# A change to a kernel

A Trainium2 kernel in raw Bass. Each change is traced through the code before it is run; then its result is given, and at the end why.

## The inputs

From the reference program:

~~~python
D_MODEL = 1024
BATCH = 1
SEQ = 256
DEPTH = 2
N_MEM = 256
A_HEADS = 4
A_QK_DIM = 64
A_V_DIM = 2 * A_QK_DIM
A_QK_COLS = A_HEADS * 2 * A_QK_DIM
A_WIDTH = A_HEADS * A_V_DIM
POOL_WINDOWS = (2, 4, 8, 16)
POOL_GROUPS = len(POOL_WINDOWS)
POOL_GROUP_DIM = (D_MODEL // 2) // POOL_GROUPS
POOL_WIDTH = POOL_GROUPS * POOL_GROUP_DIM
EVEN_IN = 2 * A_QK_COLS + A_WIDTH + POOL_WIDTH
EVEN_MIX = A_WIDTH + POOL_WIDTH
CONV_WIDTH = 3
CONV_DIM = D_MODEL
X_HEADS = 4
X_HEAD_DIM = D_MODEL // X_HEADS
D_FF = 4 * D_MODEL
REL_BUCKETS = 32
REL_MAX_EXACT = REL_BUCKETS // 2
REL_MAX_DIST = 128
Q_BLOCK = 128
N_EVEN = (DEPTH + 1) // 2
N_ODD = DEPTH // 2
EPS = 1e-6
DEPTH_2 = 1
FOX_HEADS = 8
FOX_HEAD_DIM = 64
FOX_WIDTH = FOX_HEADS * FOX_HEAD_DIM
RET_HEADS = 4
RET_HEAD_DIM = 128
RET_WIDTH = RET_HEADS * RET_HEAD_DIM
MIX_WIDTH = FOX_WIDTH + RET_WIDTH
D_FF_2 = 4 * D_MODEL
RET_CHUNK = 128
ROPE_BASE = 10000.0
N_MOD = 6
IN_COLS = 4 * FOX_WIDTH + FOX_HEADS + 4 * RET_WIDTH
def setup_inputs(seed=0):
    out = dict(first_inputs(seed))
    for name, value in second_inputs(seed + 1).items():
        if name != "x":
            out[name + "_2"] = value
    return out
def setup_inputs(seed=0):
    import zlib
    import numpy as np
    out = dict(_drawn_inputs(seed))
    spreads = {}
    factors = {'mem_norm_g': 8.0,
     'norm_xattn_g': 8.0,
     'final_norm_g': 2.728,
     'lambda_q1': 8.0,
     'subln_g': 4.621,
     'q_norm_gain_2': 8.0,
     'k_norm_gain_2': 8.0,
     'fox_out_gain_2': 30.102,
     'ret_out_gain_2': 27.244}
    for name, (base, spread) in spreads.items():
        noise = np.random.default_rng([zlib.crc32(name.encode()), seed]).standard_normal(out[name].shape)
        drawn = base * np.exp(spread * noise) if base else spread * noise
        out[name] = __import__('jax').numpy.asarray(drawn.astype(out[name].dtype))
    for name, factor in factors.items():
        out[name] = (out[name] * factor).astype(out[name].dtype)
    return out
~~~

## The kernel

This version passes the check below. Parts that the changes do not touch are left out, as marked.

~~~python
from contextlib import ExitStack
import math
import numpy as np
import concourse.bass as bass
from concourse import mybir
F32 = mybir.dt.float32
F32R = mybir.dt.float32r
BF16 = mybir.dt.bfloat16
ALU = mybir.AluOpType
ACT = mybir.ActivationFunctionType
AX_X = mybir.AxisListType.X
P = 128
D = 1024
S = 256
T = S // P
KC = D // P
NB = 512
HC = KC // 2
HALF = HC * NB
RING = 4
# ... lines 21 to 64 left out
UNIT = {}
# ... lines 66 to 68 left out
    UNIT[_name] = len(UNITS)
# ... lines 70 to 75 left out
ORDER = []
# ... lines 77 to 84 left out
POS = {half: p for p, half in enumerate(ORDER)}
# ... lines 86 to 90 left out
class Signal:
    def __init__(self, sem, labels):
        self.sem = sem
# ... lines 94 to 96 left out
    def at(self, label):
        return self.sem, self.value[label]
    def up(self, label):
        assert self.order[self.raised] == label, (self.order[self.raised], label)
        self.raised += 1
        return self.sem, 1
def constants():
# ... lines 104 to 126 left out
    decay = np.where(diff[:, None, :] >= 0,
# ... lines 128 to 141 left out
def program(nc, ctx, d, out):
    def sb(name, shape, dt=F32):
        return ctx.enter_context(nc.sbuf_tensor(name, shape, dt))
    def sem(name):
        return ctx.enter_context(nc.semaphore(name))
    def signal(name, labels):
        return Signal(sem(name), labels)
    raw = sb("raw", [P, RING, HC, NB])
    hi = sb("hi", [P, RING, HC, NB], F32R)
    lo = sb("lo", [P, RING, HC, NB], F32R)
    xt = sb("xt", [P, KC, 2, S], F32R)
    xt_hi, xt_lo = xt[:, :, 0, :], xt[:, :, 1, :]
    yt_hi = sb("yt_hi", [P, KC, S], F32R)
    yt_lo = sb("yt_lo", [P, KC, S], F32R)
    with nc.sbuf_tensor("mt", [P, KC, 2, S], F32R) as mt:
# ... lines 157 to 162 left out
    ident = sb("ident", [P, P])
# ... lines 164 to 175 left out
    lam = sb("lam", [P, 8])
# ... lines 177 to 181 left out
    gain_col, q_scale = sb("gain_col", [P, KC]), sb("q_scale", [P, T])
    ps = ctx.enter_context(nc.psum_tensor("ps", [P, 8, NB], F32))
# ... lines 184 to 191 left out
    def cut(ap, a):
        return ap.rearrange("p (a b) -> p a b", a=a)
# ... lines 194 to 199 left out
    kv_k, kv_v = w(5120, KC, S), w(7168, T, D)
# ... lines 201 to 203 left out
    gain, gain_rows = w(9216, D), w(9216, P)[0:KC]
    pool_t, a_t = w(10240, 4, S), w(10240, 2, 4, P)
    bucket_m, rel, bias_row = w(10368, 384), w(10752, 4), w(10756, 384)
    diff_o, diff_sq = w(0, 4, S), w(1024, 4, S)
    cq_t, p_t = w(0, KC, S), w(2048, 2, 4, P)
# ... lines 209 to 233 left out
    rq_t, rk_t, rv_nat = w(5120, 4, S), w(6144, 4, S), w(7168, T, NB)
    ret_p, decay_m = w(2048, 4, S + P), w(1024, 4, S)
    gate_m_row, scale_f_row, shift_f_row, gate_f_row = w(0, D), w(10240, D), w(4096, D), w(7168, D)
    gated = w(5120, 2 * T, NB)
    mod_dram = nc.dram_tensor("mod_rows", (48, P), F32, kind="Internal").ap()
    def mod_row(n):
        return bass.AP(tensor=mod_dram.tensor, offset=n * D, ap=[[0, P], [1, D]])
# ... lines 241 to 253 stand in the diff
    bias_stored, out_stored = sem("bias_stored"), sem("out_stored")
    stat_tiles = [(n, t) for n in STATS for t in range(T)]
    norm_tiles = [(n, t) for n in NORMS for t in range(T)]
    EARLY = [("mix0", t) for t in range(T)] + [("mem", t) for t in range(T)]
    SQ_ORDER = []
    for _n in STATS:
        if _n not in ("final", "mix2"):
            SQ_ORDER += [(_n, t, b) for t in range(T) for b in range(2)]
    ROOT_ORDER = [(n, t) for n, t, b in SQ_ORDER if b == 1]
    squares = signal("squares_summed", SQ_ORDER)
    mean_done = signal("mean_done", [x for x in ROOT_ORDER if x[0] != "mlp2"])
# ... lines 265 to 271 stand in the diff
    set_up = sem("constants_set")
    bias_masked = signal("bias_masked", [0, 1])
    pool_y_ready = signal("pool_y_ready", [0, 1])
    YT = [("pool", 0), ("pool", 1), ("diff", 0), ("diff", 1), ("conv", 0), ("conv", 1)]
    yt_ready = signal("yt_ready", YT)
    yt_hi_ready = signal("yt_hi_ready", YT[0:4] + [("x0", hd) for hd in range(4)] + YT[4:6]
                         + [("x1", hd) for hd in range(4)]
# ... lines 279 to 281 left out
    GROUPS = [(name, g) for name in ("d", "x0", "x1") for g in range(4)]
# ... lines 283 to 305 left out
    mod_turned, mod_stored = signal("mod_turned", [0, 1]), sem("mod_stored")
# ... lines 307 to 334 left out
    fill_count = [0] * 8
    def fill(label):
        return fills[label][1]
    def read(label):
        n, _, k = fills[label]
        return freed[n], k
    def free(label):
# ... lines 342 to 349 stand in the diff
    for _u in range(NU):
        name = NAME[_u]
        if (name in ("q0", "q1")
                or (name == "conv" and (_u - UNIT["conv"]) % 3 == 0)
                or (name in ("mlp0", "mlp1", "mlp2") and (_u - UNIT[name]) % 4 < 2
                    and (int(name[3]), (_u - UNIT[name]) // 4, (_u - UNIT[name]) % 4) not in BY_TILE)):
            MERGED.append(_u)
# ... lines 357 to 361 left out
    def _(pe):
        XT, YT_, MT = (xt_hi, xt_lo, xt), (yt_hi, yt_lo), (mt_hi, mt_lo, mt)
        def claim(n, label):
            if claims[n]:
                pe.wait_ge(freed[n], claims[n])
            claims[n] += 1
            fills[label] = (n, None, claims[n])
            return ps[:, n, :]
        def filled_by(mm, label):
            n, _, k = fills[label]
            fill_count[n] += 1
            fills[label] = (n, (filled[n], fill_count[n]), k)
            mm.then_inc(filled[n], 1)
        def used(mm, u, b, label=None):
            p = POS[(u, b)]
            mm.then_inc(half_used, 1)
            if label is not None:
                n, _, k = fills[label]
                fills[label] = (n, (half_used, p + 1), k)
        def need(u, b):
            pe.wait_ge(lo_ready, split_count(POS[(u, b)]))
# ... lines 383 to 385 left out
        def unit_w(u, x, banks, waits=((), ()), hooks={}):
            for b in range(2):
                slot = POS[(u, b)] % RING
                for j in range(4):
# ... lines 390 to 394 left out
                    if b == 0 and j % 2 == 0:
                        claim(banks[j // 2], ("u", u, j // 2))
                    o = ps[:, banks[j // 2], (j % 2) * S:(j % 2 + 1) * S]
                    for k in range(HC):
                        c = b * HC + k
                        for n, (xs, ws) in enumerate(((x[0], hi), (x[0], lo), (x[1], hi))):
                            mm = pe.matmul(o, ws[:, slot, k, j * P:(j + 1) * P], xs[:, c, :],
                                           start=(c == 0 and n == 0 and j % 2 == 0),
                                           stop=(c == KC - 1 and n == 2), skip_group_check=True)
                    if b == 1 and j == 1:
                        filled_by(mm, ("u", u, 0))
                used(mm, u, b, ("u", u, 1) if b else None)
        def unit_m(u, x, banks, waits=((), ()), hooks={}):
            for b in range(2):
                slot = POS[(u, b)] % RING
                for j in range(4):
# ... lines 411 to 415 left out
                    if b == 0:
                        claim(banks[j], ("u", u, j))
# ... lines 418 to 428 left out
        def tile_half(u, b, x, t, n, first, last, hooks={}, key=None, lower=None):
            slot = POS[(u, b)] % RING
            for k in range(HC):
                if key + (k,) in hooks:
                    hooks[key + (k,)]()
                c = b * HC + k
                for i, (xs, ws) in enumerate(((x[0], hi), (x[0], lo), (x[1], hi))):
                    if lower is not None and k == 0 and i == 2:
                        pe.wait_ge(*lower)
                    mm = pe.matmul(ps[:, n, :], xs[:, c, t * P:(t + 1) * P], ws[:, slot, k, :],
                                   start=(first and k == 0 and i == 0), stop=(last and k == HC - 1 and i == 2),
                                   skip_group_check=True)
            return mm
# ... lines 442 to 458 left out
        def pair(u, waits=((), ()), hooks={}, first=True, last=True):
# ... lines 460 to 469 left out
            for t in range(T):
                for n in range(2):
# ... lines 472 to 476 left out
                    mm = tile_half(u + n, 1, YT_, t, 2 * t + n, False, last, hooks, (1, n, t))
                    if last:
                        fills["u", u + n, t] = (2 * t + n, None, claims[2 * t + n])
                    if t == 0 and last:
                        filled_by(mm, ("u", u + n, t))
                    if t == 1:
                        used(mm, u + n, 1, ("u", u + n, t) if last else None)
        def transposes(n, t):
            pe.wait_ge(*normed.at((n, t)))
            for j in range(2):
                o = claim(turn_bank(t, j), (n, t, j))
                for k in range(HC):
                    c = j * HC + k
                    mm = pe.transpose(o[:, k * P:(k + 1) * P], hn[:, t, c * P:(c + 1) * P], ident[:, :])
                filled_by(mm, (n, t, j))
        def transposes_by_half(n, t):
            for j in range(2):
                pe.wait_ge(*rows_ready.at((n, t, j)))
                o = claim(turn_bank(t, j), (n, t, j))
                for k in range(HC):
                    c = j * HC + k
                    mm = pe.transpose(o[:, k * P:(k + 1) * P], hn[:, t, c * P:(c + 1) * P], ident[:, :])
                filled_by(mm, (n, t, j))
# ... lines 500 to 507 left out
        def turn_probs(grp, e, heads, tiles, part=0, n=6):
            o = claim(n, ("t", grp, part))
            for i, (a, b) in enumerate([(a, b) for a in heads for b in tiles]):
                mm = pe.transpose(o[:, i * P:(i + 1) * P], e[:, a, b * P:(b + 1) * P], ident[:, :])
            filled_by(mm, ("t", grp, part))
        def head_sums(name, halves, sq):
            pe.wait_ge(set_up, 4)
            pe.wait_ge(*hsq.at(name))
            o = claim(4, ("h", name))
            n = halves.shape[1]
            for t in range(T):
                for c in range(4):
                    mm = pe.matmul(o[:, (4 * t + c) * n:(4 * t + c + 1) * n],
                                   sq[:, c, t * P:(t + 1) * P], halves, start=True, stop=True,
                                   skip_group_check=True)
            filled_by(mm, ("h", name))
        def head_back(name, wide=None):
            pe.wait_ge(*hinverse.at(name))
            for b in range(2):
                o = claim(4 + b, ("b", name, b))
                for c in (2 * b, 2 * b + 1):
                    for t in range(T):
# ... lines 530 to 532 left out
                        mm = pe.matmul(o[:, (c % 2) * S + t * P:(c % 2) * S + (t + 1) * P],
                                       r, ident[:, :], start=True, stop=True, skip_group_check=True)
                filled_by(mm, ("b", name, b))
        def mod_turn(n, b):
            def run():
                pe.wait_ge(*mod_ready.at(n))
                o = claim(b, ("mod", n))
                filled_by(pe.transpose(o[0:24, 0:P], mod[:, 24 * n:24 * n + 24], ident[:, :]), ("mod", n))
# ... lines 541 to 561 stand in the diff
                pe.wait_ge(*rstd_done.at(("mix0", t)))
                c = stat_tiles.index(("mix0", t))
                mm = pe.matmul(o[:, t * P:(t + 1) * P], rstd[:, c:c + 1].to_broadcast((P, P)), ident[:, :],
                               start=True, stop=True, skip_group_check=True)
            filled_by(mm, "key_scale")
        pe.wait_ge(loaded["ident"], 16)
        pe.wait_ge(loaded["gain_mix0"], 16)
# ... lines 569 to 592 stand in the diff
        evicted(UNIT["l0_u"])
        for g in range(4):
            n = g // 2
            if g % 2 == 0:
                claim(4 + n, ("pool_t", n))
            for t in range(T):
                mm = pe.matmul(ps[:, 4 + n, (g % 2) * S + t * P:(g % 2 + 1) * S], u_nat[:, t, g * P:(g + 1) * P],
                               pool_m[:, t, g, t * P:], start=(t == 0), stop=(t == T - 1), skip_group_check=True)
            if g % 2 == 1:
                filled_by(mm, ("pool_t", n))
        def pooled():
            for g in range(4):
                n = g // 2
                if g % 2 == 0:
                    pe.wait_ge(*read(("pool_t", n)))
                    claim(6 + n, ("pool_y", n))
                mm = pe.matmul(ps[:, 6 + n, (g % 2) * S:(g % 2 + 1) * S], pool_w[:, g, :], pool_t[:, g, :],
                               start=True, stop=True, skip_group_check=True)
                if g % 2 == 1:
                    filled_by(mm, ("pool_y", n))
        unit_x(UNIT["l0_v"], XT, (2, 3),
               hooks={(0, 1): turn("mem")[0], (1, 0): turn("mem")[1], (1, 1): pooled})
        evicted(UNIT["l0_q"])
        evicted(UNIT["l0_k"])
        def diff_scores(g):
            def run():
                hg, qt = g // 2, g % 2
                nk = P * (qt + 1)
                for s in range(2):
                    o = claim(4 + s, ("s", ("d", g), s))
                    r = slice(64 * s, 64 * s + 64)
                    for a in range(2):
                        mm = pe.matmul(o[:, a * S:a * S + nk], q_t[r, 2 * hg + a, qt * P:(qt + 1) * P],
                                       k_t[r, 2 * hg + a, 0:nk], start=True, stop=True, skip_group_check=True)
                    filled_by(mm, ("s", ("d", g), s))
# ... lines 628 to 633 left out
        def diff_values(g):
            def run():
# ... lines 636 to 639 left out
                if qt == 0:
                    claim(7, ("o", ("d", hg)))
                for a in range(2):
                    for kt in range(qt + 1):
                        mm = pe.matmul(ps[:, 7, a * S + qt * P:a * S + (qt + 1) * P],
                                       v_nat[:, kt, (2 * hg + a) * P:(2 * hg + a + 1) * P],
                                       a_t[:, g % 2, a * (qt + 1) + kt, :],
                                       start=(kt == 0), stop=(kt == qt), skip_group_check=True)
                if qt == 1:
                    filled_by(mm, ("o", ("d", hg)))
# ... lines 650 to 652 left out
        unit_w(kv0, MT, (0, 1), split("mem"), {(0, 2): diff_scores(1), (1, 1): diff_turn(0)})
# ... lines 654 to 772 left out
        def forget_sums():
            pe.wait_ge(loaded["const2"], 16)
# ... lines 775 to 822 left out
        def fox_turned(n, b):
            def run():
# ... lines 825 to 827 left out
                for k in range(4):
# ... lines 829 to 833 left out
                    mm = pe.transpose(o[:, k * P:(k + 1) * P], src, ident[:, :])
                filled_by(mm, ("et", n))
            return run
        def fox_values(qt, b):
            def run():
# ... lines 839 to 842 left out
                o = claim(b, ("no", "fo", qt))
                for hd in range(8):
                    for kt in range(qt + 1):
                        p = e_t0[:, hd, :] if qt == 0 else e_t1[:, 2 * hd + kt, :]
                        mm = pe.matmul(o[:, hd * 64:(hd + 1) * 64], p, fv_nat[:, kt, hd * 64:(hd + 1) * 64],
                                       start=(kt == 0), stop=(kt == qt), skip_group_check=True)
                filled_by(mm, ("no", "fo", qt))
            return run
        def nat_turned(label, ready, src, t, b):
            def run():
                pe.wait_ge(*ready)
                o = claim(b, label)
                for k in range(4):
                    mm = pe.transpose(o[:, k * P:(k + 1) * P], src[:, t, k * P:(k + 1) * P], ident[:, :])
                filled_by(mm, label)
            return run
        unit_x(UNIT["rk"], XT, (0, 1), hooks={(0, 0): together(fox_turned(0, 6), fox_turned(1, 7)),
# ... lines 860 to 863 left out
        unit_x(UNIT["rv"], XT, (2, 3), hooks={(0, 0): fox_turned(5, 6), (0, 1): fox_values(1, 7), (1, 0): mod_turn(1, 6),
                                              (1, 1): together(*rq_turned)})
        def ret_scores(a):
            def run():
# ... lines 868 to 870 left out
                o = claim(4 + a, ("rs", a))
                pe.matmul(o[:, 0:S], rk_t[:, a, 0:P], rq_t[:, a, :], start=True, stop=True, skip_group_check=True)
                filled_by(pe.matmul(o[:, S:S + P], rk_t[:, a, P:S], rq_t[:, a, P:S], start=True, stop=True,
                                    skip_group_check=True), ("rs", a))
            return run
        unit_x(UNIT["fog"], XT, (0, 1), hooks={(0, 1): together(*rk_turned), (1, 0): together(ret_scores(0), ret_scores(1)),
                                               (1, 1): together(ret_scores(2), ret_scores(3))})
        def ret_values(qt, b):
            def run():
                for t in range(qt + 1):
                    pe.wait_ge(*read(("u", UNIT["rv"], t)))
                o = claim(b, ("no", "ro", qt))
                for a in range(4):
                    pe.wait_ge(*decayed.at((a, 1)))
                    for kt in range(qt + 1):
                        p = ret_p[:, a, qt * P:(qt + 1) * P] if kt == 0 else ret_p[:, a, S:S + P]
                        mm = pe.matmul(o[:, a * P:(a + 1) * P], p, rv_nat[:, kt, a * P:(a + 1) * P],
                                       start=(kt == 0), stop=(kt == qt), skip_group_check=True)
                filled_by(mm, ("no", "ro", qt))
# ... lines 890 to 892 left out
        unit_x(UNIT["rg"], XT, (2, 3), hooks={(0, 1): together(ret_values(0, 4), ret_values(1, 5)),
                                              (1, 0): mixed_turned["fo", 0], (1, 1): mixed_turned["fo", 1]})
        def late_heads(t):
            return lambda: pe.wait_ge(*read(("mixed", "ro", t)))
        pair(UNIT["out2"], ((read(("mixed", "fo", 0)), read(("mixed", "fo", 1))), ()),
             {(0, 0, 1): mixed_turned["ro", 0], (0, 1, 0): mixed_turned["ro", 1],
              (1, 0, 0): late_heads(0), (1, 0, 1): late_heads(1),
              (1, 1, 1, 3): lambda: transposes_by_half("mlp2", 0)})
# ... lines 901 to 914 stand in the diff
            if p == 6:
                sp.dma_start(flat(pool_w), d["pool_w"]).then_inc(loaded["pool"], 16)
                sp.dma_start(work[:, 5120:7168], d["pool"]).then_inc(loaded["pool"], 16)
            if p >= RING:
                sp.wait_ge(lo_ready, split_count(p - RING))
            sp.dma_start(raw[:, p % RING], d["weights"][2 * u + b]).then_inc(landed[p % RING], 16)
        last = UNIT["mlp2"] + 14
        for t in range(T):
            for n in range(2):
                sp.wait_ge(*read(("u", last + n, t)))
                blk = slice(n * NB, (n + 1) * NB)
                sp.dma_start(out[t * P:(t + 1) * P, blk], h[:, t, blk]).then_inc(out_stored, 16)
        sp.wait_ge(out_stored, 64)
    @block.scalar
    def _(act):
        steps = [0]
        halves = [0]
        def step(ins):
            steps[0] += 1
            ins.then_inc(act_step, 1)
            act.wait_ge(act_step, steps[0])
        def landings(p):
# ... lines 937 to 951 stand in the diff
            act.wait_ge(landed[p % RING], 16 * landings(p))
            if p >= RING:
                act.wait_ge(half_used, p - RING + 1)
            if ORDER[p][0] - UNIT["out2"] in (0, 1):
                gains = "retg" if ORDER[p][1] else "foxg"
                for k in range(HC):
                    ins = act.activation(hi[:, p % RING, k], raw[:, p % RING, k], ACT.Copy, scale=col(gains, k))
                ins.then_inc(hi_ready, 1)
            elif ORDER[p][0] in QUERIES:
                act.activation(hi[:, p % RING], raw[:, p % RING], ACT.Copy, scale=1.0 / 16).then_inc(hi_ready, 1)
            else:
                act.activation(hi[:, p % RING], raw[:, p % RING], ACT.Copy).then_inc(hi_ready, 1)
        def hi_in_pieces(p, name):
# ... lines 965 to 968 left out
            act.activation(hi[:, p % RING, 0:2], raw[:, p % RING, 0:2], ACT.Copy).then_inc(*hi_piece.up(name))
            act.activation(hi[:, p % RING, 2:4], raw[:, p % RING, 2:4], ACT.Copy).then_inc(hi_ready, 1)
        def refill(u, b):
            if POS[(u, b)] + RING < NH:
                hi_half(POS[(u, b)] + RING)
        def copy0(u, dst, mid=None, scale=None):
# ... lines 975 to 980 left out
            (act.activation(dst, src, ACT.Copy) if scale is None else act.activation(dst, src, ACT.Copy, scale=scale))\
                .then_inc(*free(("u", u, 0)))
            refill(u, 1)
        def low_parts(u, dst, parts=range(2)):
            for n in parts:
# ... lines 986 to 989 left out
                act.activation(dst[:, 2 * n:2 * n + 2, :], ps[:, b0:b0 + 2, S:NB], ACT.Copy)\
# ... lines 991 to 998 left out
        def sum_squares(n, t, b, src):
            c = 2 * stat_tiles.index((n, t)) + b
            junk = late[:, (2 * t + b) * NB:(2 * t + b + 1) * NB] if n == "mlp2" else hn[:, t, b * NB:(b + 1) * NB]
            act.activation(junk, src[:, b * NB:(b + 1) * NB], ACT.Square, scale=1.0 / 32,
# ... lines 1003 to 1007 left out
        def turned_hi_part(n, t, j, dst):
            act.wait_ge(*fill((n, t, j)))
            act.activation(dst[:, j * HC:(j + 1) * HC, t * P:(t + 1) * P], cut(bank((n, t, j)), HC),
                           ACT.Copy).then_inc(*turned_hi.up((n, t, j)))
# ... lines 1012 to 1014 left out
        def keep_turned(grp, dst, part=0):
# ... lines 1016 to 1018 left out
            act.activation(dst, cut(bank(label), 4)[:, 0:n, :], ACT.Copy).then_inc(*free(label))
        def head_roots(name, n, width):
            act.wait_ge(*fill(("h", name)))
            act.activation(head_inv[:, 0:n], bank(("h", name))[:, 0:n], ACT.Sqrt, bias=eps[:, :], scale=1.0 / width)\
                .then_inc(*free(("h", name)))
        def mod_kept(n):
            act.wait_ge(*fill(("mod", n)))
            act.activation(mod_t[n], bank(("mod", n))[0:24, 0:P], ACT.Copy).then_inc(*free(("mod", n)))
        def split_hi(label, dst, src, *wait):
            act.wait_ge(*wait)
            act.activation(dst, src, ACT.Copy).then_inc(*yt_hi_ready.up(label))
        act.dma_start(ident[:, :], d["ident"]).then_inc(loaded["ident"], 16)
        act.dma_start(gain_rows, d["gains"][0].rearrange("(c p) -> c p", c=KC)).then_inc(loaded["gain_mix0"], 16)
        act.dma_start(bucket_m[0:BUCKETS, :], d["bucket"]).then_inc(loaded["rel"], 16)
        act.dma_start(rel[0:BUCKETS, :], d["rel_bias"]).then_inc(loaded["rel"], 16)
# ... lines 1034 to 1055 stand in the diff
        for pad in (ff_hi, ff_lo):
            act.activation(pad[:, 64:], ident[:, 0:120], ACT.Copy).then_inc(pad_set, 1)
        act.wait_ge(*lam_sums.at(1))
        for n in range(2):
            act.activation(lam[:, 2 + n:3 + n], lam[:, n:n + 1], ACT.Exp).then_inc(*lam_exp.up(n))
        first_rstd = stat_tiles.index(("mix0", 0))
        copy0(UNIT["l0_u"], u_nat[:, 0, :], lambda: act.wait_ge(*rstd_done.at(("mix0", 0))),
# ... lines 1063 to 1065 left out
        act.activation(key_scale, bank("key_scale")[:, 0:S], ACT.Copy).then_inc(*free("key_scale"))
        act.wait_ge(loaded["mem"], 32)
        for t in range(T):
            for b in range(2):
                sum_squares("mem", t, b, mem_rows[:, t, :])
        stream(UNIT["l0_k"])
        for b in range(2):
            act.wait_ge(*fill(("pool_t", b)))
            act.activation(pool_t[:, 2 * b:2 * b + 2, :], cut(bank(("pool_t", b)), 2), ACT.Copy)\
# ... lines 1075 to 1077 left out
        turned_hi_parts("mem", 0, mt_hi)
        turned_hi_parts("mem", 1, mt_hi)
        act.wait_ge(*fill(("u", UNIT["l0_v"], 0)))
        act.activation(v_nat[:, 0, :], bank(("u", UNIT["l0_v"], 0)), ACT.Copy,
                       scale=rstd[:, first_rstd:first_rstd + 1]).then_inc(*free(("u", UNIT["l0_v"], 0)))
        for b in range(2):
            label = ("pool_y", b)
            act.wait_ge(*fill(label))
            for a in range(2):
                g = 2 * b + a
                ins = act.activation(pool_y[:, g, :], cut(bank(label), 2)[:, a, :], ACT.Copy,
                                     scale=col("pool_scale", g))
            ins.then_inc(*free(label))
            split_hi(("pool", b), yt_hi[:, 2 * b:2 * b + 2, :], pool_y[:, 2 * b:2 * b + 2, :],
                     *read(label))
        def diff_exps(g):
# ... lines 1094 to 1096 left out
            for s in range(2):
                for a in range(2):
                    n = 4 * g + 2 * s + a
                    ins = act.activation(e[:, s, a, 0:nk], e[:, s, a, 0:nk], ACT.Exp, bias=shift[:, n:n + 1],
                                         accum_out=total[:, n:n + 1])
            ins.then_inc(*diff_exp.up(g))
        def diff_keep(g):
            keep_turned(("d", g), a_t[:, g % 2, 0:2 * (g % 2 + 1), :])
        def diff_out(hg):
            label = ("o", ("d", hg))
            act.wait_ge(*fill(label))
            act.activation(diff_o[:, 2 * hg:2 * hg + 2, :], cut(bank(label), 2), ACT.Copy).then_inc(*free(label))
# ... lines 1109 to 1122 left out
        act.activation(kv_k[:, 4:6, :], cut(bank(("u", kv0 + 1, 0)), 2), ACT.Copy).then_inc(*free(("u", kv0 + 1, 0)))
# ... lines 1124 to 1172 left out
        def cross(x):
            u, uo = UNIT["q" + x[1]], UNIT["o" + x[1]]
            def exps(hd):
                act.wait_ge(*shift_ready.at((x, hd)))
                e = cut(hn[:, hd // 2, (hd % 2) * NB:(hd % 2 + 1) * NB], 2)
                for t in range(T):
                    n = 2 * hd + t
                    ins = act.activation(e[:, t, :], cut(bank(("s", (x, hd))), 2)[:, t, :], ACT.Exp,
                                         bias=shift[:, n:n + 1], accum_out=total[:, n:n + 1])
                ins.then_inc(*free(("s", (x, hd))))
            def keep(hd):
                act.wait_ge(*fill(("t", (x, hd))))
                act.activation(p_t[:, hd % 2], cut(bank(("t", (x, hd))), 4), ACT.Copy).then_inc(*free(("t", (x, hd))))
# ... lines 1186 to 1247 left out
        act.wait_ge(loaded["ff"], 16)
        act.activation(ff_hi[:, 0:64], ff_raw, ACT.Copy).then_inc(*ff_hi_ready.up(0))
# ... lines 1250 to 1271 left out
        for t in range(T):
            act.wait_ge(*fin_r.at(("1", t)))
            act.activation(h[:, t, :], hgn[:, t, :], ACT.Copy, scale=rstd[:, 14 + t:15 + t]).then_inc(*h_scaled.up(t))
# ... lines 1275 to 1288 left out
        act.wait_ge(loaded["const2"], 16)
        act.wait_ge(*lf_step.at("a"))
        act.activation(lf_a[0:8], lf_a[0:8], ACT.Exp, scale=-1.0).then_inc(*lf_act.up("exp"))
        act.wait_ge(*lf_act.at("exp"))
        act.activation(lf_a[0:8], lf_a[0:8], ACT.Ln, bias=tri_m[0:8, P - 1:P]).then_inc(*lf_act.up("ln"))
        head_squares("fq", 0, ("u", UNIT["fq"], 0), 64)
        act.wait_ge(*fill("lf"))
        act.activation(lf_nat, bank("lf")[:, 0:16], ACT.Copy).then_inc(*free("lf"))
        head_squares("fq", 1, ("u", UNIT["fq"], 1), 64)
        refill(UNIT["fq"], 0)
        def aug_kept(t):
            act.wait_ge(*gk_ready.at(0))
            for i in range(2):
                label = ("aug", "fk", t, i)
                act.wait_ge(*fill(label))
                act.activation(fk_t[0:65, 4 * i:4 * i + 4, t * P:(t + 1) * P], cut(bank(label)[0:65], 4), ACT.Copy,
                               scale=gk[0:65, :]).then_inc(*free(label))
# ... lines 1306 to 1308 left out
        def tile_copy(u, t, dst):
            label = ("u", UNIT[u], t)
            act.wait_ge(*fill(label))
            act.activation(dst, bank(label), ACT.Copy).then_inc(*free(label))
        tile_copy("fv", 0, fv_nat[:, 0, :])
        def fox_exps(g):
# ... lines 1315 to 1317 left out
            for i, hd in enumerate(heads):
                n = 8 * qt + hd
                dst = e0[:, hd, :] if qt == 0 else (e1a if hd < 4 else e1b)[:, hd % 4, :]
                ins = act.activation(dst, bank(("fs", g))[:, i * nk:(i + 1) * nk], ACT.Exp, bias=shift[:, n:n + 1],
                                     accum_out=total[:, n:n + 1])
            ins.then_inc(*free(("fs", g)))
        def fox_kept(n):
# ... lines 1325 to 1327 left out
            act.activation(dst, cut(bank(label), 4), ACT.Copy).then_inc(*free(label))
# ... lines 1329 to 1349 left out
        def rope_kept(x, t, dst):
            label = ("rt", x, t)
            act.wait_ge(*fill(label))
            act.activation(dst[:, :, t * P:(t + 1) * P], cut(bank(label), 4), ACT.Copy).then_inc(*free(label))
# ... lines 1354 to 1382 left out
        hi_in_pieces(POS[(UNIT["mlp2"], 1)], "mlp2")
# ... lines 1384 to 1386 left out
    def _(dve):
        steps = [0]
        halves = [0]
        def step(ins, wait=True):
            steps[0] += 1
            ins.then_inc(vec_step, 1)
            if wait:
                dve.wait_ge(vec_step, steps[0])
        def lo_chunk(p, k):
# ... lines 1396 to 1410 stand in the diff
            dve.wait_ge(hi_ready, split_count(p))
            if ORDER[p][0] - UNIT["out2"] in (0, 1):
                gains = "retg" if ORDER[p][1] else "foxg"
                for k in range(HC):
                    ins = dve.scalar_tensor_tensor(lo[:, p % RING, k], raw[:, p % RING, k], col(gains, k),
                                                   hi[:, p % RING, k].bitcast(F32), ALU.mult, ALU.subtract)
                ins.then_inc(lo_ready, 1)
                return
            if ORDER[p][0] in QUERIES:
                dve.scalar_tensor_tensor(lo[:, p % RING], raw[:, p % RING], 1.0 / 16, hi[:, p % RING].bitcast(F32),
                                         ALU.mult, ALU.subtract).then_inc(lo_ready, 1)
                return
            dve.tensor_tensor(lo[:, p % RING], raw[:, p % RING], hi[:, p % RING].bitcast(F32), ALU.subtract)\
                .then_inc(lo_ready, 1)
        def refill(u, b):
            if POS[(u, b)] + RING < NH:
                lo_half(POS[(u, b)] + RING)
        def lo_piece(p, ks, name):
            assert p == halves[0]
            if ks[1] < HC:
# ... lines 1431 to 1434 left out
            k = slice(*ks)
            ins = dve.tensor_tensor(lo[:, p % RING, k], raw[:, p % RING, k], hi[:, p % RING, k].bitcast(F32),
                                    ALU.subtract)
            if ks[1] < HC:
                step(ins, wait=False)
            else:
                ins.then_inc(lo_ready, 1)
# ... lines 1442 to 1444 left out
        def copy1(u, dst, mid=None, scale=None):
# ... lines 1446 to 1451 left out
            (dve.tensor_copy(dst, src) if scale is None else dve.tensor_scalar(dst, src, scale, None, ALU.mult))\
# ... lines 1453 to 1463 left out
        def add_residual(u, n, t):
            blk = slice(n * NB, (n + 1) * NB)
# ... lines 1466 to 1473 left out
        def add_gated(u, n, t, name):
            blk = slice(n * NB, (n + 1) * NB)
            dve.wait_ge(*gated_done.at((name, t, n)))
            dve.tensor_tensor(h[:, t, blk], h[:, t, blk], gated[:, 2 * t + n, :], ALU.add).then_inc(*free(("u", u + n, t)))
        def scaled_row(n, t, src):
            c = stat_tiles.index((n, t))
            dve.wait_ge(*rstd_done.at((n, t)))
            if n == "mix0" or n == "mem" or n in GAINS:
# ... lines 1482 to 1484 left out
        def turned_lo_part(n, t, j, dst, upper):
            dve.wait_ge(*turned_hi.at((n, t, j)))
            part = (slice(None), slice(j * HC, (j + 1) * HC), slice(t * P, (t + 1) * P))
            dve.tensor_tensor(dst[part], cut(bank((n, t, j)), HC), upper[part].bitcast(F32),
                              ALU.subtract).then_inc(*free((n, t, j)))
# ... lines 1490 to 1492 left out
        def split_lo(label, part, src):
            dve.wait_ge(*yt_hi_ready.at(label))
            dve.tensor_tensor(yt_lo[part], src, yt_hi[part].bitcast(F32), ALU.subtract)\
# ... lines 1496 to 1499 left out
        def head_norm(name, x, gains, gate=None):
            for b in range(2):
                dve.wait_ge(*fill(("b", name, b)))
                for c in (2 * b, 2 * b + 1):
                    ins = dve.scalar_tensor_tensor(x[:, c, :], x[:, c, :], gains[c % len(gains)],
                                                   cut(bank(("b", name, b)), 2)[:, c % 2, :], ALU.mult, ALU.mult)
                    if c % 2 == 0:
                        step(ins, wait=False)
                ins.then_inc(*free(("b", name, b)))
            dve.wait_ge(*read(("b", name, 0)))
            dve.wait_ge(*read(("b", name, 1)))
            if gate is None:
                dve.engine_nop().then_inc(*hnormed.up(name))
            else:
                dve.tensor_tensor(x, x, gate, ALU.mult).then_inc(*hnormed.up(name))
# ... lines 1515 to 1528 stand in the diff
        dve.wait_ge(loaded["lam"], 16)
        for n in range(2):
            dve.tensor_tensor_reduce(lam_in[:, 2 * n, :], lam_in[:, 2 * n, :], lam_in[:, 2 * n + 1, :], 1.0, 0.0,
                                     ALU.mult, ALU.add, lam[:, n:n + 1]).then_inc(*lam_sums.up(n))
        step(dve.tensor_scalar(col("subln"), col("subln"), 1.0 - LAMBDA_INIT, None, ALU.mult), wait=False)
        step(dve.scalar_tensor_tensor(gk[:, :], col("qg"), 64.0 ** -0.5, col("kg"), ALU.mult, ALU.mult))
        dve.memset(gk[64:65, :], 1.0).then_inc(*gk_ready.up(0))
        b_forget = cols[:, COL["b_forget"]]
        dve.wait_ge(loaded["ident"], 16)
        dve.tensor_tensor_reduce(head_inv[:, 0:8], ident[:, 0:8], b_forget, 1.0, 0.0,
                                 ALU.mult, ALU.add, b_col[:, :]).then_inc(*b_col_ready.up(0))
        dve.wait_ge(*lam_exp.at(1))
        dve.scalar_tensor_tensor(lam[:, 4:5], lam[:, 3:4], -LAMBDA_INIT, lam[:, 2:3], ALU.add, ALU.subtract)\
            .then_inc(*lam_ready.up(0))
        first_rstd = stat_tiles.index(("mix0", 0))
        copy1(UNIT["l0_u"], u_nat[:, 1, :], lambda: dve.wait_ge(*rstd_done.at(("mix0", 1))),
              rstd[:, first_rstd + 1:first_rstd + 2])
        copy1(UNIT["l0_q"], q_t[:, 2:4, :])
        dve.wait_ge(*rstd_done.at(("mix0", 0)))
        dve.tensor_scalar(q_scale[:, :], rstd[:, first_rstd:first_rstd + T], 64.0 ** -0.5, None, ALU.mult)\
            .then_inc(*q_scaled.up(0))
        for t in range(T):
            scaled_row("mem", t, mem_rows)
# ... lines 1552 to 1560 left out
        turned_lo_parts("mem", 0, mt_lo, mt_hi)
        turned_lo_parts("mem", 1, mt_lo, mt_hi)
        for b in range(2):
            part = (slice(None), slice(2 * b, 2 * b + 2), slice(None))
# ... lines 1565 to 1568 left out
        def diff_logits(g):
# ... lines 1570 to 1572 left out
            bias = bias1 if qt else bias0
            for s in range(2):
# ... lines 1575 to 1578 left out
                dve.scalar_tensor_tensor(e[:, s, :, 0:nk], cut(bank(label), 2)[:, :, 0:nk], q_scale[:, qt:qt + 1],
                                         bias[:, 2 * hg:2 * hg + 2, 0:nk], ALU.mult, ALU.add)\
                    .then_inc(*free(label))
            cs = slice(4 * g, 4 * g + 4)
# ... lines 1583 to 1585 left out
        def diff_probs(g):
# ... lines 1587 to 1590 left out
            step(dve.tensor_scalar(inv[:, 4 * g + 2:4 * g + 4], inv[:, 4 * g + 2:4 * g + 4], lam[:, 4:5], None,
# ... lines 1592 to 1595 left out
            for a in range(2):
                ins = dve.scalar_tensor_tensor(e[:, 0, a, 0:nk], e[:, 1, a, 0:nk],
                                               inv[:, 4 * g + 2 + a:4 * g + 3 + a], e[:, 0, a, 0:nk],
                                               ALU.mult, ALU.add)
            ins.then_inc(*probs_ready.up(("d", g)))
# ... lines 1601 to 1606 left out
        label = ("u", UNIT["l0_v"], 1)
# ... lines 1608 to 1728 left out
        def cross(x):
# ... lines 1730 to 1735 left out
            def probs(hd):
# ... lines 1737 to 1739 left out
                for t in range(T):
                    ins = dve.tensor_scalar(e[:, t, :], e[:, t, :], inv[:, 2 * hd + t:2 * hd + t + 1], None, ALU.mult)
                    if t == 0:
                        step(ins, wait=False)
                ins.then_inc(*probs_ready.up((x, hd)))
# ... lines 1745 to 1768 left out
        def ada_columns(load):
            dve.wait_ge(ada_landed, 16 * (load + 1))
            for n in range(ADA_COLS):
                c = ADA_COLS * load + n
                ins = dve.tensor_tensor_reduce(ada[:, n, :], ada[:, n, :], c_act, 1.0, 0.0, ALU.mult, ALU.add,
                                               mod[:, c:c + 1])
            ins.then_inc(ada_used, 1)
# ... lines 1776 to 1819 left out
        for b in range(2):
# ... lines 1821 to 1834 left out
            for tap in range(3):
                for c in range(4):
                    wcol = col("conv", 8 * tap + 4 * b + c)
                    z = z_pad[:, c, tap:tap + S]
                    if tap == 0:
                        ins = dve.tensor_scalar(conv_y[:, c, :], z, wcol, None, ALU.mult)
                    else:
                        ins = dve.scalar_tensor_tensor(conv_y[:, c, :], z, wcol, conv_y[:, c, :], ALU.mult,
                                                       ALU.add)
                    step(ins, wait=(c == 3))
# ... lines 1845 to 1927 left out
        dve.wait_ge(*fill("ff"))
        dve.tensor_scalar(lf_z[0:8], bank("ff")[0:8, 0:S], b_col[0:8, :], None, ALU.add).then_inc(*free("ff"))
        dve.wait_ge(*read("ff"))
# ... lines 1931 to 1951 left out
        label = ("u", UNIT["fv"], 1)
# ... lines 1953 to 1994 left out
        label = ("u", UNIT["rv"], 1)
# ... lines 1996 to 1998 left out
        def decay(a):
# ... lines 2000 to 2018 left out
        dve.wait_ge(loaded["decay"], 16)
# ... lines 2020 to 2048 left out
    def _(gp):
# ... lines 2050 to 2070 left out
        gp.wait_ge(*read("bias_row"))
        gp.dma_start(row_dram, bias_row[0:4, :]).then_inc(bias_stored, 16)
        gp.dma_start(cols[:, :], d["cols"]).then_inc(loaded["consts"], 16)
        gp.dma_start(lam_in, d["lam"].to_broadcast((P, 4, 64))).then_inc(loaded["lam"], 16)
        for t in range(T):
            gp.dma_start(mem_rows[:, t, :], d["mem"][t * P:(t + 1) * P, :]).then_inc(loaded["mem"], 16)
# ... lines 2077 to 2083 left out
        gp.wait_ge(loaded["ident"], 16)
        gp.tensor_copy(ident_bf[:, :], ident[:, :]).then_inc(set_up, 1)
        roots("mem")
        gp.wait_ge(bias_stored, 32)
        for dst, offset, n in ((bias1, P - 1, S), (bias0, S - 1, P)):
            src = bass.AP(tensor=rows_dram.tensor, offset=offset, ap=[[383, P], [384 * P, 4], [1, n]])
            gp.dma_start(dst, src).then_inc(loaded["bias"], 16)
        next_gain("mem", "x0")
        gp.wait_ge(loaded["bias"], 32)
# ... lines 2093 to 2118 left out
        gp.dma_start(ff_raw, d["ff"].rearrange("p a b -> p (a b)")).then_inc(loaded["ff"], 16)
# ... lines 2120 to 2124 left out
        gp.dma_start(w(10240, 512), d["second"]).then_inc(loaded["const2"], 16)
# ... lines 2126 to 2160 left out
        gp.dma_start(flat(decay_m), d["decay"]).then_inc(loaded["decay"], 16)
# ... lines 2162 to 2178 left out
def kernel(**inputs):
# ... lines 2180 to 2183 left out
    weights = {"ab_in": a["ab_w_in"][0], "conv_in": a["conv_w_in"][0], "conv_out": a["conv_w_out"][0],
# ... lines 2185 to 2225 left out
~~~

## The check

Each version is built for the chip and then run in the instruction-level simulator with its race detector on. The run must end, and the outputs must be finite and agree with the reference within bounds. A version can fail by a data race, a semaphore race, a deadlock, NaN or inf, wrong values, a read of memory that it has not written, or a refusal by the build. The simulator fills memory that was never written with NaN and refuses most reads of bytes that still belong to an earlier tile.

## Change 1, to the kernel above

~~~diff
--- before.py
+++ after.py
@@ -241,13 +241,13 @@
     row_dram = nc.dram_tensor("bias_row_store", (4, 384), F32, kind="Internal").ap()
     rows_dram = nc.dram_tensor("bias_rows", (4, P, 384), F32, kind="Internal").ap()
     landed = [sem(f"half_landed{n}") for n in range(RING)]
-    chunk_landed = [sem(f"first_chunk_landed{n}") for n in range(2 * HC)]
+    chunk_landed = [sem(f"first_chunks_landed{n}") for n in range(HC)]
     hi_ready, lo_ready = sem("hi_ready"), sem("lo_ready")
     half_used = sem("half_used")
     filled = [sem(f"bank_filled{n}") for n in range(8)]
     freed = [sem(f"bank_freed{n}") for n in range(8)]
     ada_landed, ada_used = sem("ada_landed"), sem("ada_used")
-    loads = (["x0_0", "x0_1", "x1", "ident", "mem", "consts", "rel", "lam", "pool", "bias", "c", "ff", "const2", "decay",
+    loads = (["x0", "x1", "ident", "mem", "consts", "rel", "lam", "pool", "bias", "c", "ff", "const2", "decay",
               "scale_m", "shift_m", "gate_m", "scale_f", "shift_f", "gate_f"]
              + ["gain_" + g for g in GAINS])
     loaded = {name: sem("loaded_" + name) for name in loads}
@@ -265,7 +265,7 @@
     rstd_done = signal("rstd_done", ROOT_ORDER)
     normed = signal("normed", [x for x in norm_tiles if x[0] not in ("mix0", "mix2", "mlp2")])
     turned_hi = signal("transposed_hi", [(n, t, j) for n, t in norm_tiles if n != "mix0" for j in range(2)])
-    x_hi = signal("first_rows_hi", [(t, j, r) for j in range(2) for t in range(T) for r in range(2)])
+    x_hi, x_lo = signal("first_rows_hi", range(KC)), signal("first_rows_lo", range(0, KC, 2))
     q_scaled = signal("query_scale", [0])
     pad_set = sem("pad_set")
     vec_step, act_step = sem("vector_step"), sem("scalar_step")
@@ -342,8 +342,6 @@
         return freed[fills[label][0]], 1
     def bank(label):
         return ps[:, fills[label][0], :]
-    def first_bank(t, j, r):
-        return 4 + 2 * j + r if t == 0 else 2 + 2 * j + r
     def turn_bank(t, j):
         return 4 + 2 * (T - 1 - t) + j
     MERGED = []
@@ -541,21 +539,35 @@
             return run
         def bias_rows():
             pe.wait_ge(loaded["rel"], 32)
-            o = claim(6, "bias_row")
+            o = claim(3, "bias_row")
             filled_by(pe.matmul(o[0:4, 0:384], rel[0:BUCKETS, :], bucket_m[0:BUCKETS, :], start=True, stop=True),
                       "bias_row")
-        def first_lo(k):
-            return lambda: pe.wait_ge(lo_ready, k + 1)
         def first_rows(t):
-            for j in range(2):
-                pe.wait_ge(loaded[f"x0_{j}" if t == 0 else "x1"], 16)
-                for r in range(2):
-                    label = ("mix0", t, j, r)
-                    o = claim(first_bank(t, j, r), label)
-                    for k in range(2):
-                        c = j * HC + 2 * r + k
-                        mm = pe.transpose(o[:, k * P:(k + 1) * P], h[:, t, c * P:(c + 1) * P], ident[:, :])
-                    filled_by(mm, label)
+            pe.wait_ge(loaded[f"x{t}"], 16)
+            for n in range(HC):
+                o = claim(4 + n, ("mix0", n)) if t == 0 else ps[:, 4 + n, :]
+                for k in range(2):
+                    c = 2 * n + k
+                    mm = pe.transpose(o[:, (2 * k + t) * P:(2 * k + t + 1) * P], h[:, t, c * P:(c + 1) * P],
+                                      ident[:, :])
+                if t == T - 1:
+                    filled_by(mm, ("mix0", n))
+        def first_unit(u):
+            for c in range(KC):
+                b, k = c // HC, c % HC
+                pe.wait_ge(lo_ready, c + 1)
+                pe.wait_ge(*(x_lo.at(c) if c % 2 == 0 else read(("mix0", c // 2))))
+                for t in range(T):
+                    if c == 0:
+                        claim(t, ("u", u, t))
+                    for i, (xs, ws) in enumerate(((xt_hi, hi), (xt_hi, lo), (xt_lo, hi))):
+                        mm = pe.matmul(ps[:, t, :], xs[:, c, t * P:(t + 1) * P], ws[:, POS[(u, b)], k, :],
+                                       start=(c == 0 and i == 0), stop=(c == KC - 1 and i == 2),
+                                       skip_group_check=True)
+                    if c == KC - 1 and t == 0:
+                        filled_by(mm, ("u", u, 0))
+                if k == HC - 1:
+                    used(mm, u, b, ("u", u, 1) if b else None)
         def key_scales():
             o = claim(6, "key_scale")
             for t in range(T):
@@ -569,24 +581,9 @@
         o = claim(3, "gain_col")
         filled_by(pe.transpose(o[:, 0:KC], gain_rows, ident[0:KC, 0:KC]), "gain_col")
         first_rows(0)
-        u = UNIT["l0_u"]
-        for b in range(2):
-            if b == 1:
-                bias_rows()
-            for t in range(T):
-                if t == 1:
-                    if b == 0:
-                        first_rows(1)
-                    for r in range(2):
-                        pe.wait_ge(*read(("mix0", 1, b, r)))
-                if b == 0:
-                    claim(t, ("u", u, t))
-                mm = tile_half(u, b, XT, t, t, b == 0, b == 1,
-                               {(b, 0, k): first_lo(HC * b + k) for k in range(HC)}, (b, t))
-                if b == 1 and t == 0:
-                    filled_by(mm, ("u", u, 0))
-                if t == 1:
-                    used(mm, u, b, ("u", u, 1) if b else None)
+        bias_rows()
+        first_rows(1)
+        first_unit(UNIT["l0_u"])
         unit_w(UNIT["l0_q"], XT, (2, 3))
         unit_w(UNIT["l0_k"], XT, (0, 1), hooks={(0, 2): key_scales})
         pe.wait_ge(loaded["pool"], 32)
@@ -901,14 +898,12 @@
         mlp(2, "mlp2", by_tile=True)
     @block.sync
     def _(sp):
-        for j in range(2):
-            half = slice(j * NB, (j + 1) * NB)
-            sp.dma_start(h[:, 0, half], d["x"][0:P, half]).then_inc(loaded[f"x0_{j}"], 16)
+        for t in range(T):
+            sp.dma_start(h[:, t, :], d["x"][t * P:(t + 1) * P, :]).then_inc(loaded[f"x{t}"], 16)
         for p, (u, b) in enumerate(ORDER[0:2]):
-            if p == 1:
-                sp.dma_start(h[:, 1, :], d["x"][P:S, :]).then_inc(loaded["x1"], 16)
-            for k in range(HC):
-                sp.dma_start(raw[:, p, k], d["weights"][2 * u + b][:, k]).then_inc(chunk_landed[HC * p + k], 16)
+            for n in range(2):
+                ks = slice(2 * n, 2 * n + 2)
+                sp.dma_start(raw[:, p, ks], d["weights"][2 * u + b][:, ks]).then_inc(chunk_landed[2 * p + n], 16)
         for p, (u, b) in enumerate(ORDER):
             if p < 2:
                 continue
@@ -937,15 +932,13 @@
             return p // RING + (p % RING > 1)
         def hi_chunk(p, k):
             halves[0] = p + 1
-            act.wait_ge(chunk_landed[HC * p + k], 16)
+            act.wait_ge(chunk_landed[2 * p + k // 2], 16)
             act.activation(hi[:, p, k], raw[:, p, k], ACT.Copy).then_inc(hi_ready, 1)
-        def first_hi(t, j, r):
-            act.wait_ge(*fill(("mix0", t, j, r)))
-            for k in range(2):
-                c = j * HC + 2 * r + k
-                ins = act.activation(xt_hi[:, c, t * P:(t + 1) * P], bank(("mix0", t, j, r))[:, k * P:(k + 1) * P],
-                                     ACT.Copy, scale=gain_col[:, c:c + 1])
-            ins.then_inc(*x_hi.up((t, j, r)))
+        def first_hi(c):
+            label = ("mix0", c // 2)
+            act.wait_ge(*fill(label))
+            act.activation(xt_hi[:, c, :], cut(bank(label), 2)[:, c % 2, :], ACT.Copy, scale=gain_col[:, c:c + 1])\
+                .then_inc(*x_hi.up(c))
         def hi_half(p):
             assert p == halves[0]
             halves[0] += 1
@@ -1034,22 +1027,20 @@
         act.wait_ge(*fill("gain_col"))
         act.activation(gain_col[:, :], bank("gain_col")[:, 0:KC], ACT.Copy).then_inc(*free("gain_col"))
         act.wait_ge(*read("gain_col"))
-        for p in range(2):
-            first_hi(0, p, 0)
-            hi_chunk(p, 0)
-            first_hi(0, p, 1)
-            for k in range(1, HC):
-                hi_chunk(p, k)
-            for r in range(2):
-                first_hi(1, p, r)
-        act.wait_ge(*fill("bias_row"))
-        act.activation(bias_row[0:4, :], bank("bias_row")[0:4, 0:384], ACT.Copy).then_inc(*free("bias_row"))
+        first_hi(0)
+        first_hi(1)
+        for c in range(KC):
+            hi_chunk(c // HC, c % HC)
+            if c == 0:
+                act.wait_ge(*fill("bias_row"))
+                act.activation(bias_row[0:4, :], bank("bias_row")[0:4, 0:384], ACT.Copy).then_inc(*free("bias_row"))
+            if c + 2 < KC:
+                first_hi(c + 2)
         for k in range(2, RING):
             hi_half(k)
         act.dma_start(gain, d["gains"][1:2, :].to_broadcast((P, D))).then_inc(loaded["gain_mem"], 16)
         for t in range(T):
-            for load in (("x0_0", "x0_1") if t == 0 else ("x1",)):
-                act.wait_ge(loaded[load], 16)
+            act.wait_ge(loaded[f"x{t}"], 16)
             for b in range(2):
                 sum_squares("mix0", t, b, h[:, t, :])
         act.wait_ge(loaded["ident"], 16)
@@ -1396,15 +1387,12 @@
             halves[0] = p + 1
             dve.wait_ge(hi_ready, HC * p + k + 1)
             dve.tensor_tensor(lo[:, p, k], raw[:, p, k], hi[:, p, k].bitcast(F32), ALU.subtract).then_inc(lo_ready, 1)
-        def first_lo(t, j, r):
-            dve.wait_ge(*x_hi.at((t, j, r)))
-            ts = slice(t * P, (t + 1) * P)
-            for k in range(2):
-                c = j * HC + 2 * r + k
-                ins = dve.scalar_tensor_tensor(xt_lo[:, c, ts], bank(("mix0", t, j, r))[:, k * P:(k + 1) * P],
-                                               gain_col[:, c:c + 1], xt_hi[:, c, ts].bitcast(F32), ALU.mult,
-                                               ALU.subtract)
-            ins.then_inc(*free(("mix0", t, j, r)))
+        def first_lo(c):
+            label = ("mix0", c // 2)
+            dve.wait_ge(*x_hi.at(c))
+            dve.scalar_tensor_tensor(xt_lo[:, c, :], cut(bank(label), 2)[:, c % 2, :], gain_col[:, c:c + 1],
+                                     xt_hi[:, c, :].bitcast(F32), ALU.mult, ALU.subtract)\
+                .then_inc(*(x_lo.up(c) if c % 2 == 0 else free(label)))
         def lo_half(p):
             assert p == halves[0]
             halves[0] += 1
@@ -1515,14 +1503,12 @@
         def recip_total(first, n):
             cs = slice(first, first + n)
             step(dve.reciprocal(inv[:, cs], total[:, cs]))
-        for p in range(2):
-            first_lo(0, p, 0)
-            lo_chunk(p, 0)
-            first_lo(0, p, 1)
-            for k in range(1, HC):
-                lo_chunk(p, k)
-            for r in range(2):
-                first_lo(1, p, r)
+        first_lo(0)
+        first_lo(1)
+        for c in range(KC):
+            lo_chunk(c // HC, c % HC)
+            if c + 2 < KC:
+                first_lo(c + 2)
         for k in range(2, RING):
             lo_half(k)
         dve.wait_ge(loaded["consts"], 16)
~~~

### Trace

1. Hunks in order.
   - Semaphores: `chunk_landed` shrinks from 8 to 4, and `x0_0`/`x0_1` become `x0`.
   - Signals: `x_hi` is relabelled 0..7, and a new `x_lo` has labels 0, 2, 4, 6.
   - `first_bank` is removed.
   - PE: `bias_rows` moves from bank 6 to bank 3, `first_rows` fills banks 4..7 with both row tiles, and `first_unit` replaces the inline l0_u loop.
   - SP: x goes in two DMAs, then four weight DMAs of two chunks each.
   - ACT: `hi_chunk` indexes the new semaphores, `first_hi(c)` works per chunk, and the bias_row copy moves inside the loop.
   - DVE: `first_lo(c)` works per chunk, and the loop is reordered.

2. Chunk loads. SP loops p=0,1 and n=0,1 with `ks = slice(2 * n, 2 * n + 2)` and `chunk_landed[2 * p + n]`. ACT waits on `chunk_landed[2 * p + k // 2]` for 16.
   - First trip: (0,0) uses semaphore 0, and chunks 0 and 1 are covered.
   - Middle: (1,1) uses semaphore 2, covering chunks 0 and 1 of half 1.
   - Last: (1,3) uses semaphore 3, with slice 2:4.
   - Each semaphore takes exactly one DMA, so 16 means all of it landed. `landings(p)` still gives 1 for p=4, since slots 0 and 1 get no `landed` increment from p<2.

3. x loads. `loaded[f"x{t}"]` is incremented once per row tile and is waited for at 16 by PE in `first_rows(t)` and by ACT before `sum_squares`. Every printed use of the old two names is replaced. Left-out lines cannot be checked for them.

4. Transpose layout. For n, k and t the column is `(2 * k + t) * P`.
   - n=0: c=0 takes 0:128 (t=0) and 128:256 (t=1), and c=1 takes 256:384 and 384:512.
   - `cut(bank(label), 2)[:, c % 2, :]` gives 256 columns per chunk, rows of t=0 then t=1, matching `xt_hi[:, c, :]`.
   - n=3 gives c=6,7 in bank 7.
   - The bank is exactly 512 fp32. Nothing accumulates in it, so the clearing of written-bits by each transpose loses no data.

5. Are all 512 columns written before a read? `filled_by(mm, ("mix0", n))` sits on the last t=1 transpose of the bank. The t=0 transposes were issued earlier on PE, where the Trainium skill's TensorE page says matmuls complete in program order. `fills` has an entry from the t=0 claim. So `fill` gives filled[4+n] ≥ 1, after all four writes.

6. Cycle check.
   - PE: gain_col transpose, `first_rows(0)`, `bias_rows`, `first_rows(1)`, `first_unit`.
   - `bias_rows` needs rel at 32, from two DMAs that ACT issues at its start, and `claim(3)` needs freed[3] ≥ 1, which is ACT's gain_col copy, placed before `first_hi(0)`.
   - ACT then waits for filled[4], which needs only x1.
   - ACT in the loop: hi0, bias copy (filled[3] ≥ 2, already issued), first_hi 2, hi1, first_hi 3, and so on. ACT waits on nothing from DVE here.
   - DVE: first_lo 0, 1, then lo0 (hi_ready 1), first_lo 2 (x_hi 3), lo1, ..., lo7. It follows ACT's order.
   - PE waits only on DVE counts. No cycle.

7. `first_unit` waits.
   - c=0: lo_ready ≥ 1 and x_lo ≥ 1. c=1: lo_ready ≥ 2 and freed[4] ≥ 1, raised by `first_lo(1)`. c=4: lo_ready ≥ 5, x_lo ≥ 3. c=7: lo_ready ≥ 8, freed[7] ≥ 1.
   - `first_lo(c)` follows x_hi.at(c), so xt_hi is covered, and lo chunk c follows hi chunk c, so the weights are covered.
   - `x_lo.up` runs with 0, 2, 4, 6, matching its order assertion.
   - freed[4+n] receives nothing before the DVE increment, so no other increment can meet the wait.

8. Accumulation. Banks 0 and 1 are claimed at c=0 for t=0,1. `start` is true only at c=0, i=0 of each bank, so interleaving the two tiles clears nothing of the other. `filled_by` comes on t=0 at c=7. `used` comes at c=3 and c=7 on the t=1 matmul, so half_used rises by two as before, and label ("u",u,1) gets its half_used target.

9. Bank bookkeeping afterwards.
   - Bank 3 has gain_col k=1 and bias_row k=2, and l0_q's claim waits for freed[3] ≥ 2.
   - Bank 2 has no earlier claim.
   - `key_scales` on bank 6 waits for freed[6] ≥ 1, from `first_lo(5)`. pool_t on 4 and 5 waits likewise.
   - Each DVE free follows its own waits on x_hi for both chunks, so ACT's reads of the bank are also over.

10. Do ACT and DVE touch one bank at once? ACT runs `first_hi(0)` then `first_hi(1)`, both on bank 4. `x_hi.up(0)` is attached to the first, so DVE's `first_lo(0)` may read columns 0:256 of bank 4 while ACT reads columns 256:512. Nothing orders those two reads. Later pairs (2,3), (4,5) and (6,7) allow the same. The former code raised x_hi only after both chunks of a bank. The Trainium skill's PSUM page says that two engines in one bank and quadrant collide, reads against reads included. There is no write in the pair, so no value depends on the order, and a detector of ordinary memory races has no conflicting pair. Whether this check counts read against read is not shown by the printed lines. The suspicion stays open as a risk on the chip.

11. Operands. `first_lo` takes one PSUM tensor, one SBUF tensor and a [P,1] scalar, all from partition 0, and writes SBUF in F32R, as before. `first_hi` reads PSUM and writes SBUF. gain_col is written before, and ACT waits on `read("gain_col")`. DVE gets it through x_hi.

12. bias_row memory. The copy into `w(10756, 384)` happens earlier than before. The rel and bucket words are loaded before the matmul. `gp.wait_ge(*read("bias_row"))` resolves to freed[3] ≥ 2, which only ACT's bias copy can make true: l0_q's claim of bank 3 comes behind it. pool_t overlaps those words, but ACT writes it much later on. The copy's order before the storing DMA rests on the printed `gp.wait_ge(*read("bias_row"))`; the order of the pool_t write behind that DMA is not traced here.

13. Split counters. `halves[0]` is 1 through c=3 and 2 after c=7 in ACT, and the same in DVE, so `hi_half(2)` and `lo_half(2)` meet their assertions. hi_ready and lo_ready reach 8 after the two halves, as before.

14. Weighing. All counts, layouts and waits close. The riskiest new access is PE's read of xt_lo in an odd chunk, closed by `read(("mix0", c // 2))`, whose increment hangs on `first_lo` of that chunk. The only open point is step 10, two unordered reads of one PSUM bank. If the check treats that as a bank conflict, a B would be met first. With no write involved, the forecast is a pass with real doubt.

Verdict before the run: it passes the check (chance of passing: 64 in 100).

### Result

The version failed with a data race.

~~~text
PsumBankConflict: PSUM bank conflict (core 0): DVE READ(ps) and the earlier Activation READ(ps) both use PSUM bank 4, partitions 0-31, and nothing orders them: the earlier instruction is Activation instruction #7 and engine DVE is only synchronized with Activation instructions through #6.
Prior Instruction I-6967 : ACT Activation wait:S[bank_filled4]>=1 out=[dt.float32r@xt_set+512:[[4096, 128], [1, 256]]] in=[dt.float32@ps_set+2304:[[4096, 128], [1, 256]], 0, dt.float32@gain_col_set+1:[[8, 128], [1, 1]], 0] func=ActivationFunctionType.Copy  update:S[first_rows_hi]++1
Current Instruction I-8166 : DVE TensorScalarPtr wait:S[first_rows_hi]>=1 out=[dt.float32r@xt_set+256:[[4096, 128], [1, 256]]] in=[dt.float32@ps_set+2048:[[4096, 128], [1, 256]], dt.float32@gain_col_set:[[8, 128], [1, 1]], dt.float32@xt_set:[[4096, 128], [1, 256]]] op0=AluOpType.mult reverse0=False op1=AluOpType.subtract reverse1=False apply_transpose=False is_tensor_scalar_addr=False is_scalar_tensor_tensor=True is_tensor_tensor_scan=False negate_second_output=False  update:S[first_rows_lo]++1
~~~

## Trying a fix

Step 10 of the trace found this: `first_lo(0)` passes at `first_rows_hi` >= 1, while Activation instruction #7, `first_hi(1)`, still reads bank 4. The check counts read against read. DVE must wait for the odd chunk's `x_hi`; one line cures all four banks.

~~~diff
--- before.py
+++ after.py
@@ -1390,5 +1390,5 @@
         def first_lo(c):
             label = ("mix0", c // 2)
-            dve.wait_ge(*x_hi.at(c))
+            dve.wait_ge(*x_hi.at(c | 1))
             dve.scalar_tensor_tensor(xt_lo[:, c, :], cut(bank(label), 2)[:, c % 2, :], gain_col[:, c:c + 1],
                                      xt_hi[:, c, :].bitcast(F32), ALU.mult, ALU.subtract)\
~~~

`c | 1` makes DVE wait for counts 2, 4, 6 and 8, so both ACT reads of banks 4 to 7 end before DVE reads. ACT waits on nothing from DVE in this stretch, so the later wait closes no cycle, and no count changes. The remaining risk is a second fault hidden by the first, chiefly the earlier bias copy or bank 3's reuse beside left-out lines; the printed claims cover the banks. Chance of passing: 88 in 100.

The patched version passed the check.

The run confirms that the wait at `c | 1` ends the bank conflict, and no second fault showed; the patched version was not run on a chip. The patch cures the fault and keeps the chunk-wise signals and loads. It gives up DVE's start on an even chunk while ACT copies the odd chunk of the same bank, an overlap that the rule forbids. Raising `x_hi` once per bank in `first_hi` was another place to mend.

## Why change 1 failed

The Trainium skill's PSUM page decides the case: two engines must be kept apart by bank × quadrant, reads against reads included, even at disjoint columns. The earlier kernel protected this place with `ins.then_inc(*x_hi.up((t, j, r)))` after both chunks of a bank. On a chip, reads that overlap raise `PSUM_COLLISION` by the same page, and colliding readers mostly get wrong data.

The trace in hindsight. Step 10 found the exact pair and then argued it away: "There is no write in the pair, so no value depends on the order, and a detector of ordinary memory races has no conflicting pair." The first half is false by the PSUM page cited one sentence earlier, which says that colliding reads return wrong data. The second half assumed an ordinary detector, which the check's text does not promise. The printed `x_hi.up(c)` beside `c // 2` was enough to see the missing order, and the page's rule made it a fault.

Step 14 repeats the slip: with "With no write involved" it turns a certain missing order into "real doubt", and it names the `xt_lo` read as the riskiest access although step 10 held a riskier one. Step 10's remark that the pairs (2,3), (4,5) and (6,7) allow the same holds by the code: `first_lo(2)` waits for `x_hi` at 3, and `first_hi(3)` lies beyond it. In the patched version each of these waits counts both chunks.

Step 6 says that filled[4] "needs only x1". PE runs `bias_rows` before `first_rows(1)`, so it also needs rel and freed[3]. ACT issues or raises both before `first_hi(0)`. The sentence "PE waits only on DVE counts" fits `first_unit` alone, since PE's claim of bank 3 in `bias_rows` waits for ACT's gain_col copy. The step's finding of no cycle holds.

To carry over. When a change makes a per-bank signal per-chunk, check that no other engine is let into the PSUM bank, in the same quadrant, while the signalling engine still has an access there that nothing orders after the other engine's, even if both only read disjoint columns.
